# A change to a kernel

A Trainium2 kernel in Tile for eight cores. Each change is traced through the code before it is run; then its result is given, and at the end why.

## The inputs

From the reference program:

~~~python
D_MODEL = 1024
BATCH = 1
SEQ = 1024
DEPTH = 1
RET_HEADS = 4
RET_QK_DIM = D_MODEL // RET_HEADS
RET_V_DIM = 2 * RET_QK_DIM
RET_QK_WIDTH = RET_HEADS * RET_QK_DIM
RET_V_WIDTH = RET_HEADS * RET_V_DIM
RET_CHUNK = 128
ROPE_BASE = 10000.0
LRU_WIDTH = D_MODEL
LRU_BLOCK = 256
LRU_BLOCKS = LRU_WIDTH // LRU_BLOCK
LRU_CONV = 4
LRU_C = 8.0
FFN_HIDDEN = ((8 * D_MODEL // 3 + 255) // 256) * 256
FFN_CONV = 3
NORM_EPS = 1e-6
GN_EPS = 1e-5
IN_SIZES = (RET_QK_WIDTH, RET_QK_WIDTH, RET_V_WIDTH, RET_V_WIDTH, LRU_WIDTH, LRU_WIDTH, D_MODEL, D_MODEL)
IN_WIDTH = sum(IN_SIZES)
SPLIT_POINTS = [int(v) for v in np.cumsum(IN_SIZES)[:-1]]
kernel_name = "hybrid_retention_rglru_convffn"
_drawn_inputs = setup_float32
def setup_float32(seed: int = 0) -> dict:
    key = jax.random.key(0)
    ks = jax.random.split(key, 24)
    f = jnp.float32
    def nrm(k, shape, scale):
        return jax.random.normal(k, shape, f) * scale
    u = jax.random.uniform(ks[12], (DEPTH, LRU_WIDTH), f, 0.9, 0.999)
    a0 = u ** (1.0 / LRU_C)
    return {
        "x": nrm(ks[0], (BATCH, SEQ, D_MODEL), 1.0),
        "in_norm_g": 1.0 + nrm(ks[1], (DEPTH, D_MODEL), 0.02),
        "w_in": nrm(ks[2], (DEPTH, D_MODEL, IN_WIDTH), D_MODEL ** -0.5),
        "ret_gn_g": 1.0 + nrm(ks[3], (DEPTH, RET_V_WIDTH), 0.02),
        "w_ret_o": nrm(ks[4], (DEPTH, RET_V_WIDTH, D_MODEL), RET_V_WIDTH ** -0.5),
        "lru_conv_w": nrm(ks[5], (DEPTH, LRU_CONV, LRU_WIDTH), LRU_CONV ** -0.5),
        "lru_conv_b": nrm(ks[6], (DEPTH, LRU_WIDTH), 0.02),
        "lru_w_a": nrm(ks[7], (DEPTH, LRU_BLOCKS, LRU_BLOCK, LRU_BLOCK), LRU_BLOCK ** -0.5),
        "lru_b_a": nrm(ks[8], (DEPTH, LRU_BLOCKS, LRU_BLOCK), 0.02),
        "lru_w_i": nrm(ks[9], (DEPTH, LRU_BLOCKS, LRU_BLOCK, LRU_BLOCK), LRU_BLOCK ** -0.5),
        "lru_b_i": nrm(ks[10], (DEPTH, LRU_BLOCKS, LRU_BLOCK), 0.02),
        "lru_a_param": jnp.log(a0) - jnp.log1p(-a0),
        "w_rnn_o": nrm(ks[13], (DEPTH, LRU_WIDTH, D_MODEL), LRU_WIDTH ** -0.5),
        "w_out": nrm(ks[14], (DEPTH, D_MODEL, D_MODEL), D_MODEL ** -0.5),
        "ffn_norm_g": 1.0 + nrm(ks[15], (DEPTH, D_MODEL), 0.02),
        "w_up": nrm(ks[16], (DEPTH, D_MODEL, 2 * FFN_HIDDEN), D_MODEL ** -0.5),
        "ffn_conv_w": nrm(ks[17], (DEPTH, FFN_CONV, 2 * FFN_HIDDEN), FFN_CONV ** -0.5),
        "ffn_conv_b": nrm(ks[18], (DEPTH, 2 * FFN_HIDDEN), 0.02),
        "w_down": nrm(ks[19], (DEPTH, FFN_HIDDEN, D_MODEL), FFN_HIDDEN ** -0.5),
        "final_norm_g": 1.0 + nrm(ks[20], (D_MODEL,), 0.02),
    }
def setup_float32(seed=0):
    import zlib
    import numpy as np
    out = dict(_drawn_inputs(seed))
    spreads = {}
    factors = {'in_norm_g': 3.117,
     'ret_gn_g': 8.0,
     'lru_b_a': 54.286,
     'lru_b_i': 40.632,
     'ffn_norm_g': 11.371,
     'ffn_conv_b': 11.302,
     'final_norm_g': 8.7,
     'lru_conv_b': 3.65}
    for name, (base, spread) in spreads.items():
        noise = np.random.default_rng([zlib.crc32(name.encode()), seed]).standard_normal(out[name].shape)
        drawn = base * np.exp(spread * noise) if base else spread * noise
        out[name] = __import__('jax').numpy.asarray(drawn.astype(out[name].dtype))
    for name, factor in factors.items():
        out[name] = (out[name] * factor).astype(out[name].dtype)
    return out
def setup_inputs():
    return {k: jnp.asarray(v).astype(jnp.bfloat16) for k, v in setup_float32(0).items()}
~~~

## The kernel

This version passes the check below. Parts that the changes do not touch are left out, as marked.

~~~python
import numpy as np
import ml_dtypes
from contextlib import ExitStack
from concourse import mybir, bass
from concourse.libnrt import get_dma_mask_from_physical, logical_to_physical_core_id, PhysicalAddress
BF = mybir.dt.bfloat16
F32 = mybir.dt.float32
ACT = mybir.ActivationFunctionType
ALU = mybir.AluOpType
ET = mybir.EngineType
GROUPS = [list(range(8))]
HB = ("core_a", "core_b")
FH = 2816
FM = 2048
def input_shard_spec():
    return {
        "ret_gn_g": (None, HB),
        "lru_conv_w": (None, None, HB),
        "lru_conv_b": (None, HB),
        "lru_w_a": (None, HB, None, None),
        "lru_b_a": (None, HB, None),
        "lru_w_i": (None, HB, None, None),
        "lru_b_i": (None, HB, None),
        "lru_a_param": (None, HB),
    }
def peer_of(arm, rank):
    base = arm.logical - arm.logical % 8
    ph = logical_to_physical_core_id(base + rank, arm.node_id_4, trn_type="TRN2")
    return PhysicalAddress.from_phys(ph), get_dma_mask_from_physical(int(arm) % 128, ph)
def tables():
    j = np.arange(128, dtype=np.float32)
# ... lines 32 to 34 left out
    for r in range(8):
        h, half = r // 2, r % 2
        n = np.arange(512, dtype=np.float64)
        lg = np.log1p(-np.exp2(-5.0 - h))
        ang = ((n + 512 * half).astype(np.float32)[None, :] * inv[:, None].astype(np.float32)).astype(np.float64)
        dq = np.exp(lg * n)
        dk = np.exp(-lg * n) / 16.0
# ... lines 42 to 44 left out
        rot[r, :, 3] = np.sin(ang) * dk
        flg[r, :, 0] = 1.0 if half == 0 else 0.0
        flg[r, :, 1] = np.exp(lg * 512) if half == 0 else 0.0
    return rot.reshape(8, 128, 2048).astype(ml_dtypes.bfloat16), flg
def pair_send(tc, cc, sem, dst, src):
    for arm in tc.SwitchCoreId([ET.Pool], n=512):
        me = arm.logical % 8
        pa, mask = peer_of(arm, me ^ 1)
        cc.remote_dma_fused([
            bass.RemoteDMATransfer(
                dma_engine_mask=mask, srcs=[src], dsts=[bass.Dst(dst, rid=pa.rid, pnc=pa.pnc, write_sem=sem.sem)]
            )
        ])
    cc.wait_inc(sem, 16, acquire=[dst])
def kernel(tc, ins, outs):
    nc = tc.nc
    with ExitStack() as es:
        keep = es.enter_context(tc.tile_pool(name="keep", bufs=1))
        wpool = es.enter_context(tc.tile_pool(name="wp", bufs=8))
        psp = es.enter_context(tc.tile_pool(name="psp", bufs=8, space=bass.MemoryType.PSUM))
        R = {}
        R["halo"] = keep.tile([128, 2, 4], BF, name="halo_r")
        R["state"] = keep.tile([128, 2, 512], BF, name="state_r")
        R["carry"] = keep.tile([128, 2], F32, name="carry_r")
        R["z"] = keep.tile([128, 8, 512], BF, name="z_r")
        R["hz"] = keep.tile([128, 8, 256], BF, name="hz_r")
        R["mx"] = keep.tile([128, 2, 512], BF, name="mx_r")
        R["big"] = keep.tile([128, 2, 8, 516], BF, name="big")
        R["a"] = keep.tile([128, 4, 8, 128], BF, name="a_r")
        shared = [t[:] for t in R.values()]
        with tc.collective(replica_groups=GROUPS, shared_outs=shared, sems=19) as cc:
            with tc.manual_schedule(engines={ET.PE, ET.SP, ET.DVE, ET.Activation, ET.Pool}):
                body(tc, nc, ins, outs, cc, cc.sems, R, keep, wpool, psp)
def body(tc, nc, ins, outs, cc, S, R, keep, wpool, psp):
    V, A, G, T = nc.vector, nc.scalar, nc.gpsimd, nc.tensor
    mm = T.matmul
    ds = bass.ds
    x, w_in = ins["x"][0], ins["w_in"][0]
    mul, add, sub = ALU.mult, ALU.add, ALU.subtract
    def ps(shape=(128, 512), dt=F32):
        return psp.tile(list(shape), dt, tag="b", name="psb")
    rot_np, flg_np = tables()
    p_, f_ = np.arange(128)[:, None], np.arange(128)[None, :]
    cst_np = np.concatenate([np.eye(128, dtype=np.float32), (f_ >= p_).astype(np.float32)], axis=1).astype(ml_dtypes.bfloat16)
    rot_d = nc.inline_tensor(rot_np, name="rot_tab")
    flg_d = nc.inline_tensor(flg_np, name="flg_tab")
    cst_d = nc.inline_tensor(cst_np, name="cst_tab")
    s1 = tc.tile_pool(name="s1", bufs=1)
    s1p = s1.__enter__()
    wz = keep.tile([128, 512], BF, name="wz")
    V.memset(wz[:], 0.0)
    def warm(n):
        o = ps()
        for _ in range(n):
            mm(o[:], lhsT=wz[:, 0:128], rhs=wz[:], start=True, stop=True)
    def r2(shape, dt, name):
        return s1p.tile(shape, dt, tag="r2", bufs=9, name=name)
    def r4(shape, dt, name):
        return s1p.tile(shape, dt, tag="r4", bufs=4, name=name)
    cst = keep.tile([128, 256], BF, name="cst")
    A.dma_start(out=cst[:], in_=cst_d[:, :])
    gin = keep.tile([8, 128], BF, name="gin")
    G.dma_start(out=gin[:], in_=ins["in_norm_g"][0].rearrange("(a b) -> a b", b=128))
    A.preload_act_table_set("natural_log_exp_and_others")
    rix = {}
    def r128(ap):
        return ap.rearrange("(a b) -> a b", b=128)
    rowsA = s1p.tile([20, 128], BF, name="rowsA")
    pos = 0
    small = []
    for nm, ap, n in (
# ... lines 116 to 121 left out
    ):
        small.append((pos, n, ap))
        rix[nm] = pos
        pos += n
    pid = nc.partition_id()
    grp = pid // 2
    par = pid % 2
    flg = keep.tile([128, 2], F32, name="flg")
    ident, mask = cst[:, 0:128], cst[:, 128:256]
    xt = [r2([128, 1024], BF, f"xt{t}") for t in range(4)]
    def load_xt(e, t):
        e.dma_start(out=xt[t][:], in_=x[ds(par * 512 + t * 128, 128), :])
    load_xt(nc.sync, 0)
    load_xt(A, 1)
    load_xt(A, 2)
    def wt(name):
        return wpool.tile([128, 4096], BF, tag="W", name=name)
    def kpc(ap):
        return ap.rearrange("(k p) c -> p k c", p=128)
    def sload(dst, src):
        nc.sync.dma_start(out=dst, in_=src)
    def win(c0, n):
        return kpc(w_in[:, ds(c0, n)])
    v8 = lambda t: t.rearrange("p (k c) -> p k c", k=8)
    Wxk, Wv, Wqr, Wg = wt("Wxk"), wt("Wv"), wt("Wqr"), wt("Wg")
# ... lines 147 to 149 left out
    for kh in range(2):
        sload(w_xr[:, 4 * kh:4 * kh + 4], kpc(w_in[kh * 512:(kh + 1) * 512, ds(6144 + grp * 256, 256)]))
        if kh == 0:
            load_xt(nc.sync, 3)
    for i, (p0, n, ap) in enumerate(small):
        (G if i < 3 else A).dma_start(out=rowsA[p0:p0 + n, :], in_=ap)
    G.dma_start(out=flg[:], in_=flg_d[ds(pid, 1), :, :].rearrange("o p c -> (o p) c"))
    sload(w_k, win(1024 + grp * 256, 256))
    sload(w_v, win(2048 + grp * 512, 512))
    rot = s1p.tile([128, 4, 512], BF, name="rot")
    sload(rot[:].rearrange("p a b -> p (a b)"), rot_d[ds(pid, 1), :, :].rearrange("o p c -> (o p) c"))
    sload(w_q, win(grp * 256, 256))
    lw = s1p.tile([128, 2, 2, 256], BF, name="lw")
    sload(lw[:, 0], kpc(ins["lru_w_a"][0, 0]))
    sload(lw[:, 1], kpc(ins["lru_w_i"][0, 0]))
    sload(w_gr, win(7168 + grp * 256, 256))
    sload(w_g, win(4096 + grp * 512, 512))
    oc = ds(par * 512, 512)
    xo = keep.tile([128, 2, 1024], BF, name="xo")
    xoc = keep.tile([128, 2, 512], BF, name="xoc")
    gsink = keep.tile([128, 1], BF, name="gsink")
    def gate_on(src):
        A.activation(gsink[:], src, ACT.Copy)
    def gate(t):
        A.activation(t[:, 0:1], gsink[:], ACT.Copy, scale=0.0)
    def load_xo():
        gate(xo[:, 0])
        for a in range(2):
            sload(xo[:, a, :], x[ds(a * 512 + grp * 128, 128), :])
        sload(xoc[:], x[:, ds(par * 512, 512)].rearrange("(a n) c -> n a c", a=2)[ds(grp * 128, 128), :, :])
    def load_w(name, src):
        w = wt(name)
        gate(w)
        sload(v8(w[:]), src)
        return v8(w[:])
    onesw = keep.tile([128, 128], BF, name="onesw")
    V.memset(onesw[:], 1.0)
    eps5 = keep.tile([128, 1], F32, name="eps5")
    V.memset(eps5[:], 1e-5)
    m05 = keep.tile([128, 8], F32, name="m05")
    V.memset(m05[:], -0.5)
    onesb = keep.tile([128, 128], BF, name="onesb")
    V.memset(onesb[:], 1.0 / 512.0)
    ones32 = keep.tile([128, 128], F32, name="ones32")
    V.memset(ones32[:], 1.0)
    eps6 = keep.tile([128, 1], F32, name="eps6")
    V.memset(eps6[:], 1e-6)
    def rstd(dst, ss, n):
        tmp = keep.tile([128, 4], F32, tag="rstmp", bufs=4, name="rstmp")
        V.tensor_scalar(tmp[:, 0:n], ss, 1.0 / 1024.0, 1e-6, mul, add)
        G.tensor_tensor(dst, tmp[:, 0:n], m05[:, 0:n], ALU.pow)
    st = keep.tile([128, 16], F32, name="st")
    def sumsq(src, c, on_dve):
        junk = s1p.tile([128, 1024], BF, tag="junk", bufs=2, name="junk")
        if on_dve:
            V.scalar_tensor_tensor(junk[:], src, 1.0, src, mul, mul, accum_out=st[:, c:c + 1])
        else:
            A.activation(junk[:], src, ACT.Square, accum_out=st[:, c:c + 1])
    bigf = R["big"][:].rearrange("p h r f -> p (h r f)")
    hT = bigf[:, 0:4096].rearrange("p (k n) -> p k n", k=8)
    vsb = bigf[:, 4096:6144].rearrange("p (k n) -> p k n", k=4)
    kT = bigf[:, 6144:7168].rearrange("p (k n) -> p k n", k=2)
    qT = bigf[:, 7168:8192].rearrange("p (k n) -> p k n", k=2)
    warm(8)
    gp = ps((128, 8), BF)
    T.transpose(gp[:, 0:8], gin[:], ident[0:8, 0:8])
    ginT = keep.tile([128, 8], F32, name="ginT")
    V.tensor_copy(ginT[:], gp[:, 0:8])
    tps = [[ps((128, 4, 256), BF) for _ in range(2)] for _ in range(2)]
    o_xr = [ps(), ps()]
    def xT(t):
        for k in range(8):
            T.transpose(tps[t // 2][k % 2][:, k // 2, (t % 2) * 128:(t % 2 + 1) * 128], xt[t][:, k * 128:(k + 1) * 128], ident)
    def xT_ev(h):
        n = slice(h * 256, (h + 1) * 256)
        for k in range(8):
            if k % 2 == 0:
                V.tensor_scalar(hT[:, k, n], tps[h][0][:, k // 2, :], ginT[:, k:k + 1], None, mul)
            else:
                A.activation(hT[:, k, n], tps[h][1][:, k // 2, :], ACT.Copy, scale=ginT[:, k:k + 1])
    def xr_mm(h, k0, k1):
        n = slice(h * 256, (h + 1) * 256)
        for k in range(k0, k1):
            for c in range(2):
                mm(o_xr[c][:, n], lhsT=w_xr[:, k, c * 128:(c + 1) * 128], rhs=hT[:, k, n], start=(k == 0), stop=(k == 7), skip_group_check=True)
    xT(0)
    xT(1)
    sumsq(xt[0][:], 0, True)
    xT_ev(0)
    sumsq(xt[1][:], 1, True)
    sumsq(xt[2][:], 2, False)
    xr_mm(0, 0, 4)
    xT(2)
    xT(3)
    xr_mm(0, 4, 8)
    xT_ev(1)
    sumsq(xt[3][:], 3, True)
    xr_mm(1, 0, 8)
    A.activation(st[:, 8:12], st[:, 0:4], ACT.Ln, bias=eps6[:], scale=1.0 / 1024.0)
    A.activation(st[:, 8:12], st[:, 8:12], ACT.Exp, scale=-0.5)
    dgb = s1p.tile([128, 4, 128], BF, name="dgb")
    for t in range(4):
        V.tensor_scalar(dgb[:, t, :], ident, st[:, 8 + t:9 + t], None, mul)
    rsrow = s1p.tile([128, 512], BF, name="rsrow")
    def rowbc():
        o = ps()
        for t in range(4):
            mm(o[:, t * 128:(t + 1) * 128], lhsT=onesw[:], rhs=dgb[:, t, :], start=True, stop=True)
        A.activation(rsrow[:], o[:], ACT.Copy)
    def proj(w, cs, mid=None):
        o = [ps() for _ in cs]
        for k in range(8):
            for i, c in enumerate(cs):
                mm(o[i][:], lhsT=w[:, k, c * 128:(c + 1) * 128], rhs=hT[:, k, :], start=(k == 0), stop=(k == 7))
            if k == 3 and mid:
                mid()
        return o
    o_k = proj(w_k, (0, 1), rowbc)
    xrp = s1p.tile([128, 2, 516], BF, name="xrp")
    halo_s = s1p.tile([128, 2, 4], BF, name="halo_s")
    for c in range(2):
        V.tensor_tensor(xrp[:, c, 4:516], o_xr[c][:], rsrow[:], mul)
    V.tensor_scalar(halo_s[:], xrp[:, :, 512:516], flg[:, 0:1], None, mul)
    pair_send(tc, cc, S[0], R["halo"][:], halo_s[:])
    k_raw = r2([128, 2, 512], BF, "rraw")
    for c in range(2):
        V.tensor_tensor(k_raw[:, c, :], o_k[c][:], rsrow[:], mul)
    pp = ps((128, 24), BF)
    T.transpose(pp[:, 0:20], rowsA[:], ident[0:20, 0:20])
    prm = keep.tile([128, 20], F32, name="prm")
    V.tensor_copy(prm[:], pp[:, 0:20])
    def P(name, i=0):
        return prm[:, rix[name] + i:rix[name] + i + 1]
    accs = []
    for c in range(2):
        acc = r2([128, 512], F32, "cacc")
        A.activation(acc[:], xrp[:, c, 4:516], ACT.Identity, scale=P("convw", 6 + c), bias=P("convb", c))
        accs.append(acc)
    def rotary(raw, tab, oT):
        tmp = r4([128, 4, 512], BF, "rtmp")
        cs, sn = rot[:, tab, :], rot[:, tab + 1, :]
        V.tensor_tensor(tmp[:, 0], raw[:, 0], cs, mul)
        V.tensor_tensor(tmp[:, 1], raw[:, 1], sn, mul)
        V.tensor_tensor(oT[:, 0], tmp[:, 0], tmp[:, 1], sub)
        V.tensor_tensor(tmp[:, 2], raw[:, 0], sn, mul)
        V.tensor_tensor(tmp[:, 3], raw[:, 1], cs, mul)
        V.tensor_tensor(oT[:, 1], tmp[:, 2], tmp[:, 3], add)
    rotary(k_raw, 2, kT)
    sp = keep.tile([128, 12], F32, name="sp")
    apm = prm[:, rix["ap"]:rix["ap"] + 2]
    V.tensor_scalar(sp[:, 0:2], apm, -1.0, None, mul)
    V.tensor_tensor(sp[:, 2:4], apm, sp[:, 0:2], ALU.max)
    A.activation(sp[:, 2:4], sp[:, 2:4], ACT.Exp, scale=-1.0)
    A.activation(sp[:, 2:4], sp[:, 2:4], ACT.Ln, bias=1.0)
    V.tensor_scalar(sp[:, 0:2], sp[:, 0:2], 0.0, None, ALU.max)
    hb = keep.tile([128, 4], F32, name="hb")
    V.tensor_scalar(hb[:], prm[:, rix["ba"]:rix["ba"] + 4], 0.5, None, mul)
    V.tensor_tensor(sp[:, 0:2], sp[:, 0:2], sp[:, 2:4], add)
    for col, f in ((4, 4.0), (6, -4.0), (8, 4.0 * (1.0 + 2.0 ** -22)), (10, -8.0)):
        V.tensor_scalar(sp[:, col:col + 2], sp[:, 0:2], f, None, mul)
    def vproj(t):
        o = ps()
        for k in range(8):
            mm(o[:], lhsT=hT[:, k, t * 128:(t + 1) * 128], rhs=w_v[:, k, :], start=(k == 0), stop=(k == 7))
        vr = s1p.tile([128, 512], BF, tag="vr", bufs=4, name="vr")
        vs = s1p.tile([128, 2], F32, tag="vs", bufs=4, name="vs")
        A.activation(vr[:], o[:], ACT.Copy, scale=st[:, 8 + t:9 + t], accum_out=vs[:, 0:1])
        return vr, vs
    def vcentre(t, vr, vs):
        V.tensor_scalar(vs[:, 1:2], vs[:, 0:1], 1.0 / 512.0, None, mul)
        V.tensor_scalar(vsb[:, t, :], vr[:], vs[:, 1:2], None, sub)
    v0 = vproj(0)
    v1 = vproj(1)
    kn = s1p.tile([128, 4, 2, 128], BF, name="kn")
    tp = ps((128, 4, 2, 128), BF)
    for t in range(4):
        for c in range(2):
            T.transpose(tp[:, t, c, :], kT[:, c, t * 128:(t + 1) * 128], ident)
    A.activation(kn[:].rearrange("p a b c -> p (a b c)"), tp[:].rearrange("p a b c -> p (a b c)"), ACT.Copy)
    xc = s1p.tile([128, 2, 512], BF, name="xc")
    V.tensor_copy(xrp[:, :, 0:4], R["halo"][:])
    def conv(c):
        acc = accs[c]
        for j in range(3):
            dst = xc[:, c, :] if j == 2 else acc[:]
            V.scalar_tensor_tensor(dst, xrp[:, c, 1 + j:513 + j], P("convw", 2 * j + c), acc[:], mul, add)
    gate_on(R["halo"][:, 0, 0:1])
    load_xo()
    wm = [load_w(f"wm{i}", win(8192 + i * 1024 + par * 512, 512)) for i in range(2)]
    conv(0)
    vcentre(0, *v0)
    v2 = vproj(2)
    conv(1)
    vcentre(1, *v1)
    v3 = vproj(3)
    vcentre(2, *v2)
    vcentre(3, *v3)
    A.preload_act_table_set("exp_and_others")
    o_q = proj(w_q, (0, 1))
    q_raw = r2([128, 2, 512], BF, "rraw")
    for c in range(2):
        V.tensor_tensor(q_raw[:, c, :], o_q[c][:], rsrow[:], mul)
    for k in range(8):
        V.tensor_tensor(hT[:, k, :], hT[:, k, :], rsrow[:], mul)
    gates = []
    for c in range(2):
        pr, pi = ps(), ps()
        for gi, o in ((0, pr), (1, pi)):
            for k in range(2):
                mm(o[:], lhsT=lw[:, gi, k, c * 128:(c + 1) * 128], rhs=xc[:, k, :], start=(k == 0), stop=(k == 1))
        gates.append((pr, pi))
    tmps = []
    for c in range(2):
        pr, pi = gates[c]
        tr, ti, a, th = (r2([128, 512], F32, n) for n in ("tr", "ti", "la", "lth"))
        A.activation(tr[:], pr[:], ACT.Tanh, bias=hb[:, c:c + 1], scale=0.5)
        A.activation(ti[:], pi[:], ACT.Tanh, bias=hb[:, 2 + c:3 + c], scale=0.5)
        tmps.append((tr, ti, a, th))
    state_s = s1p.tile([128, 2, 512], BF, name="state_s")
    for c in range(2):
        o = ps()
        for t in range(4):
            mm(o[:], lhsT=kn[:, t, c, :], rhs=vsb[:, t, :], start=(t == 0), stop=(t == 3))
        A.activation(state_s[:, c, :], o[:], ACT.Copy, scale=flg[:, 1:2])
    pair_send(tc, cc, S[1], R["state"][:], state_s[:])
    gate_on(R["state"][:, 0, 0:1])
    w_rnn = load_w("w_rnn", kpc(ins["w_rnn_o"][0][:, oc]))
    w_ret = [load_w(f"w_ret{i}", kpc(ins["w_ret_o"][0][i * 1024:(i + 1) * 1024, oc])) for i in range(2)]
    w_out = wt("w_outt")
    w_out = v8(w_out[:])
    sload(w_out[:, 0:4, :], kpc(ins["w_out"][0][ds(par * 512, 512), oc]))
    sload(w_out[:, 4:8, :], kpc(ins["w_out"][0][ds(512 - par * 512, 512), oc]))
    for c in range(2):
        tr, ti, a, th = tmps[c]
        A.activation(th[:], tr[:], ACT.Tanh, bias=sp[:, 8 + c:9 + c], scale=sp[:, 4 + c:5 + c])
        A.activation(a[:], tr[:], ACT.Exp, bias=sp[:, 6 + c:7 + c], scale=sp[:, 6 + c:7 + c])
        A.activation(tr[:], tr[:], ACT.Exp, bias=sp[:, 10 + c:11 + c], scale=sp[:, 10 + c:11 + c])
    A.preload_act_table_set("sqrt_and_others")
    ub = s1p.tile([128, 2, 512], BF, name="ub")
    sq = s1p.tile([128, 2, 512], BF, name="sq")
    for c in range(2):
        tr, ti, a, th = tmps[c]
        V.scalar_tensor_tensor(ub[:, c, :], ti[:], 1.0, xc[:, c, :], add, mul)
        V.scalar_tensor_tensor(th[:], tr[:], 1.0, th[:], add, mul)
        A.activation(sq[:, c, :], th[:], ACT.Sqrt, scale=0.25)
    rotary(q_raw, 0, qT)
    hs0 = r4([128, 2, 512], F32, "hs0")
    hsb = r4([128, 2, 512], BF, "hsb")
    carry_s = s1p.tile([128, 2], F32, name="carry_s")
    for c in range(2):
        V.tensor_tensor(ub[:, c, :], ub[:, c, :], sq[:, c, :], mul)
        V.tensor_tensor_scan(hs0[:, c, :], tmps[c][2][:], ub[:, c, :], 0.0, mul, add)
        V.tensor_scalar(carry_s[:, c:c + 1], hs0[:, c, 511:512], flg[:, 0:1], None, mul)
    pair_send(tc, cc, S[2], R["carry"][:], carry_s[:])
    rowsB = keep.tile([44, 128], BF, name="rowsB")
    G.dma_start(out=rowsB[40:44, :], in_=r128(ins["ffn_norm_g"][0, ds(par * 512, 512)]))
    for i in range(2):
        bm, bx = i * FH + pid * 256, i * FH + FM + par * 384
        for t in range(5):
            src = bm + t * 128 if t < 2 else bx + (t - 2) * 128
            G.dma_start(out=rowsB[i * 20 + 3 * t:i * 20 + 3 * t + 3, :], in_=ins["ffn_conv_w"][0][:, ds(src, 128)])
        G.dma_start(out=rowsB[i * 20 + 15:i * 20 + 17, :], in_=r128(ins["ffn_conv_b"][0, ds(bm, 256)]))
        G.dma_start(out=rowsB[i * 20 + 17:i * 20 + 20, :], in_=r128(ins["ffn_conv_b"][0, ds(bx, 384)]))
    fing = keep.tile([128, 512], BF, name="fing")
    G.dma_start(out=fing[:], in_=ins["final_norm_g"][oc].partition_broadcast(128))
    gg = s1p.tile([128, 2, 512], BF, name="gg")
    A.preload_act_table_set("gelu_apprx_tanh_and_others")
    for c, o in enumerate(proj(w_gr, (0, 1))):
        A.activation(gg[:, c, :], o[:], ACT.Gelu_apprx_tanh)
    A.preload_act_table_set("silu_and_others")
    sg = r4([128, 4, 512], BF, "sg")
    for cs in ((0, 1), (2, 3)):
        for c, o in zip(cs, proj(w_g, cs)):
            A.activation(sg[:, c, :], o[:], ACT.Silu)
    hoT = keep.tile([128, 2, 8, 128], BF, name="hoT")
    own_tp = []
    def own_T():
        for a in range(2):
            tp = ps((128, 8, 128), BF)
            for k in range(8):
                T.transpose(tp[:, k, :], xo[:, a, k * 128:(k + 1) * 128], ident)
            if a == 0:
                V.tensor_tensor(hoT[:, a], tp[:], ginT[:].unsqueeze(2).to_broadcast([128, 8, 128]), mul)
            else:
                own_tp.append(tp)
    def own_ev():
        for k in range(8):
            A.activation(hoT[:, 1, k, :], own_tp[0][:, k], ACT.Copy, scale=ginT[:, k:k + 1])
    sT = s1p.tile([128, 2560], BF, name="sT")
    sTv = sT[:, 0:2048].rearrange("p (i n) -> p i n", i=4)
    sdg = sT[:].rearrange("p (i n) -> p i n", n=640)[:, :, 0:128]
    od, o0, o1 = ps((128, 4, 128)), ps(), ps()
    for i in range(4):
        for c in range(2):
            lhsT = kT[:, c, i * 128:(i + 1) * 128]
            mm(od[:, i, :], lhsT=lhsT, rhs=qT[:, c, i * 128:(i + 1) * 128], start=(c == 0), stop=(c == 1))
    for i, (o, b) in enumerate(((o0, 0), (o1, 0), (o1, 256))):
        w = 384 - i * 128
        for c in range(2):
            mm(o[:, b:b + w], lhsT=kT[:, c, i * 128:(i + 1) * 128], rhs=qT[:, c, (i + 1) * 128:512], start=(c == 0), stop=(c == 1))
    V.tensor_tensor(sdg, od[:], mask.unsqueeze(1).to_broadcast([128, 4, 128]), mul)
    A.activation(sTv[:, 0, 128:512], o0[:, 0:384], ACT.Copy)
    A.activation(sTv[:, 1, 256:512], o1[:, 0:256], ACT.Copy)
    A.activation(sTv[:, 2, 384:512], o1[:, 256:384], ACT.Copy)
    A.preload_act_table_set("natural_log_exp_and_others")
    own_T()
    hz = s1p.tile([128, 4, 2, 2, 128], BF, name="hz")
    for c in range(2):
        V.tensor_tensor_scan(hsb[:, c, :], tmps[c][2][:], ub[:, c, :], R["carry"][:, c:c + 1], mul, add)
    for c in range(2):
        V.tensor_tensor(hz[:, :, 0, c, :], hsb[:, c, :].rearrange("p (s j) -> p s j", j=128), gg[:, c, :].rearrange("p (s j) -> p s j", j=128), mul)
        V.tensor_copy(hz[:, :, 1, c, :], hz[:, :, 0, c, :])
    inc = cc.remote_dma_broadcast_einops(R["hz"][:], hz[:].rearrange("p g e c j -> p (g e) (c j)"), remote_sem=S[3], rearrange="R p S f -> S p R f")
    cc.wait_inc(S[3], inc, acquire=[R["hz"][:]])
    gate_on(R["carry"][:, 0:1])
    wup = wt("wup")
    gate(wup)
    wup = v8(wup[:])
    for i in range(2):
        sload(wup[:, :, i * 256:(i + 1) * 256], kpc(ins["w_up"][0][:, ds(i * FH + pid * 256, 256)]))
    wupx, wdn = [], []
    def load_upx(i):
        w = wt(f"wupx{i}")
        gate(w)
        wv = w[:, 0:3072].rearrange("p (k c) -> p k c", k=8)
        sload(wv, kpc(ins["w_up"][0][:, ds(i * FH + FM + par * 384, 384)]))
        wupx.append(wv)
    tz = r4([128, 4, 512], BF, "tz")
    osq = r4([128, 4, 512], BF, "osq")
    for c in range(4):
        o = ps()
        vc = slice(c * 128, (c + 1) * 128)
        for d in range(2):
            mm(o[:], lhsT=R["state"][:, d, vc], rhs=qT[:, d, :], start=(d == 0), stop=False, skip_group_check=True)
        for i in range(4):
            mm(o[:, i * 128:512], lhsT=vsb[:, i, vc], rhs=sTv[:, i, i * 128:512], start=False, stop=(i == 3), skip_group_check=True)
        A.activation(osq[:, c, :], o[:], ACT.Square)
        V.scalar_tensor_tensor(tz[:, c, :], o[:], P("gn", c), sg[:, c, :], mul, mul)
    stt = ps()
    for c in range(4):
        mm(stt[:], lhsT=onesb[:], rhs=osq[:, c, :], start=(c == 0), stop=(c == 3))
    lnv = r2([128, 512], F32, "lnv")
    rs = s1p.tile([128, 512], BF, name="rs")
    A.activation(lnv[:], stt[:], ACT.Ln, bias=eps5[:])
    A.activation(rs[:], lnv[:], ACT.Exp, scale=-0.5)
    zt = s1p.tile([128, 4, 2, 4, 128], BF, name="zt")
    for c in range(4):
        V.tensor_tensor(zt[:, :, 0, c, :], tz[:, c, :].rearrange("p (s j) -> p s j", j=128), rs[:].rearrange("p (s j) -> p s j", j=128), mul)
        if c < 2:
            A.activation(zt[:, :, 1, c, :], zt[:, :, 0, c, :], ACT.Copy)
        else:
            V.tensor_copy(zt[:, :, 1, c, :], zt[:, :, 0, c, :])
    A.preload_act_table_set("silu_and_others")
    own_ev()
    inc = cc.remote_dma_broadcast_einops(R["z"][:], zt[:].rearrange("p g e c j -> p (g e) (c j)"), remote_sem=S[4], rearrange="R p S f -> S p R f")
    cc.wait_inc(S[4], inc, acquire=[R["z"][:]])
    for a in range(2):
        sumsq(xo[:, a, :], 4 + a, True)
    rstd(st[:, 12:14], st[:, 4:6], 2)
    V.tensor_scalar(st[:, 14:16], st[:, 12:14], 0.5, None, mul)
    s1.__exit__(None, None, None)
    def load_dn(i):
        w = wt(f"wdn{i}")
        gate(w)
        wv = v8(w[:])
        if i < 2:
            src = ins["w_down"][0][0:FM, oc].rearrange("(r c) d -> c r d", c=256)[i * 128:(i + 1) * 128, :, :]
            for h in range(2):
                sload(wv[:, 4 * h:4 * h + 4], src[:, 4 * h:4 * h + 4, :])
        else:
            sload(wv[:, 0:6], kpc(ins["w_down"][0][FM:FH, oc]))
        wdn.append(wv)
    s2 = tc.tile_pool(name="s2", bufs=1)
    p2 = s2.__enter__()
    fst = keep.tile([128, 2, 20], F32, name="fst")
    ost = keep.tile([128, 2, 20], F32, name="ost")
    def hilo(dst, src):
        V.tensor_copy(dst[:, 0:1], src)
        V.tensor_tensor(dst[:, 1:2], src, dst[:, 0:1], sub)
    def ssum(buf, a):
        ss = R["big"][:, a, :, 512:514]
        V.tensor_reduce(buf[:, a, 0:4], ss.rearrange("p (g e) f -> p g e f", e=2), mybir.AxisListType.XY, add)
        rstd(buf[:, a, 4:8], buf[:, a, 0:4], 4)
    mth = p2.tile([128, 2, 2, 512], BF, name="mth")
    mrn = p2.tile([128, 2, 512], BF, name="mrn")
    mx = p2.tile([128, 2, 512], BF, name="mx")
    mxT = p2.tile([128, 2, 512], BF, name="mxT")
    x2b = p2.tile([128, 2, 512], BF, name="x2b")
    x2T = p2.tile([128, 2, 514], BF, name="x2T")
    junk = p2.tile([128, 512], BF, name="junk2")
    tmt = p2.tile([128, 2, 512], BF, name="tmt")
    mg = {}
    def mgate(a, i, k0=0, k1=8):
        if k0 == 0:
            mg[a, i] = ps()
        o = mg[a, i]
        for k in range(k0, k1):
            mm(o[:], lhsT=hoT[:, a, k, :], rhs=wm[i][:, k, :], start=(k == 0), stop=(k == 7))
        if k1 < 8:
            return
        A.activation(mth[:, a, i, :], o[:], ACT.Tanh, scale=st[:, 14 + a:15 + a])
    yn_o = {}
    def y_rnn(a, k0=0, k1=8):
        if k0 == 0:
            yn_o[a] = ps()
        o = yn_o[a]
        for kk in range(k0, k1):
            mm(o[:], lhsT=R["hz"][:, 2 * (kk // 2) + a, (kk % 2) * 128:(kk % 2 + 1) * 128], rhs=w_rnn[:, kk, :], start=(kk == 0), stop=(kk == 7))
        if k1 == 8:
            V.scalar_tensor_tensor(mrn[:, a, :], mth[:, a, 1, :], 1.0, o[:], add, mul)
    yr_o = {}
    def y_ret(a, k0=0, k1=16):
        if k0 == 0:
            yr_o[a] = ps()
        o = yr_o[a]
        for kk in range(k0, k1):
            mm(o[:], lhsT=R["z"][:, 2 * (kk // 4) + a, (kk % 4) * 128:(kk % 4 + 1) * 128], rhs=w_ret[kk // 8][:, kk % 8, :], start=(kk == 0), stop=(kk == 15))
        if k1 == 16:
            V.scalar_tensor_tensor(tmt[:, a, :], mth[:, a, 0, :], 1.0, o[:], add, mul)
            V.tensor_tensor(mx[:, a, :], tmt[:, a, :], mrn[:, a, :], add)
    def mix_T(a):
        tp = ps((128, 4, 128), BF)
        for k in range(4):
            T.transpose(tp[:, k, :], mx[:, a, k * 128:(k + 1) * 128], ident)
        V.tensor_scalar(mxT[:, a, :], tp[:].rearrange("p a b -> p (a b)"), 0.5, None, mul)
        pair_send(tc, cc, S[5 + a], R["mx"][:, a, :], mxT[:, a, :])
    def wout(a):
        o = ps()
        for kk in range(8):
            src = mxT if kk < 4 else R["mx"]
            mm(o[:], lhsT=src[:, a, (kk % 4) * 128:(kk % 4 + 1) * 128], rhs=w_out[:, kk, :], start=(kk == 0), stop=(kk == 7))
        V.tensor_tensor(x2b[:, a, :], o[:], xoc[:, a, :], add)
        A.activation(junk[:], x2b[:, a, :], ACT.Square, accum_out=fst[:, a, 8:9])
        hilo(x2T[:, a, 512:514], fst[:, a, 8:9])
    def x2_T(a):
        tp = ps((128, 4, 128), BF)
        for k in range(4):
            T.transpose(tp[:, k, :], x2b[:, a, k * 128:(k + 1) * 128], ident)
        V.tensor_tensor(x2T[:, a, 0:512].rearrange("p (a b) -> p a b", a=4), tp[:], prf[:, 40:44].unsqueeze(2).to_broadcast([128, 4, 128]), mul)
        inc = cc.remote_dma_broadcast_einops(R["big"][:, a, :, 0:514], x2T[:, a, :], remote_sem=S[7 + a], repeat="R p f -> S p R f")
        cc.wait_inc(S[7 + a], inc, acquire=[R["big"][:, a, :, 0:514]])
    prf = keep.tile([128, 44], F32, name="prf")
    def ffn_params():
        pp = ps((128, 44), BF)
        T.transpose(pp[:], rowsB[:], ident[0:44, 0:44])
        V.tensor_copy(prf[:], pp[:])
    def FW(i, j, t):
        c = i * 20 + 3 * t + j
        return prf[:, c:c + 1]
    def FB(i, t):
        c = i * 20 + 15 + t
        return prf[:, c:c + 1]
    u = p2.tile([128, 4, 1026], BF, name="u")
    V.memset(u[:, :, 0:2], 0.0)
    ux = p2.tile([128, 6, 258], BF, name="ux")
    xq = p2.tile([128, 8, 258], BF, name="xq")
    axg = p2.tile([128, 2, 2, 384], BF, name="axg")
    frs = p2.tile([128, 1026], F32, name="frs")
    V.memset(frs[:, 0:2], 0.0)
    rshl = p2.tile([128, 2, 2, 4], BF, name="rshl")
    def ffn_rs1(a):
        ssum(fst, a)
    def ffn_rs2(a):
        V.tensor_copy(rshl[:, a, 0, :], fst[:, a, 4:8])
        V.tensor_tensor(rshl[:, a, 1, :], fst[:, a, 4:8], rshl[:, a, 0, :], sub)
    def ffn_rs3(a):
        o = ps()
        for g in range(4):
            for n in range(2):
                mm(o[:, g * 128:(g + 1) * 128], lhsT=rshl[:, a, n, g:g + 1].to_broadcast([128, 128]), rhs=ident, start=(n == 0), stop=(n == 1))
        A.activation(frs[:, 2 + a * 512:514 + a * 512], o[:], ACT.Copy)
    up_o = {}
    def up_mm(a, i, t, k0=0, k1=8):
        if k0 == 0:
            up_o[a, i, t] = ps()
        o = up_o[a, i, t]
        c = i * 256 + t * 128
        h2 = R["big"][:, a, :, 0:512].rearrange("p (g e) (k j) -> p e k g j", e=2, k=4)
        for k in range(k0, k1):
            mm(o[:], lhsT=wup[:, k, c:c + 128], rhs=h2[:, k // 4, k % 4], start=(k == 0), stop=(k == 7))
        return o
    def taps1(uu, i, t):
        n = uu.shape[1] - 2
        y = p2.tile([128, 512], BF, tag="y", bufs=4, name="y")
        ya = p2.tile([128, 512], BF, tag="ya", bufs=4, name="ya")
        A.activation(y[:, 0:n], uu[:, 2:2 + n], ACT.Identity, bias=FB(i, t), scale=FW(i, 2, t))
        A.activation(ya[:, 0:n], uu[:, 1:1 + n], ACT.Copy, scale=FW(i, 1, t))
        return y, ya
    def u_of(a, i, t):
        return u[:, t * 2 + i, a * 512:a * 512 + 514]
    def u_ev(o, a, i, t):
        V.tensor_tensor(u_of(a, i, t)[:, 2:514], o[:], frs[:, 2 + a * 512:514 + a * 512], mul)
    def silu(g, n):
        sgt = p2.tile([128, 512], BF, tag="sgt", bufs=3, name="sgt")
        A.activation(sgt[:, 0:n], g[:, 0:n], ACT.Silu)
        return sgt
    def glu_send(a, t, at):
        q = a * 2 + t
        inc = cc.remote_dma_broadcast_einops(R["a"][:, q], at[:].rearrange("p g e j -> p (g e) j"), remote_sem=S[9 + q], rearrange="R p S f -> S p R f")
        cc.wait_inc(S[9 + q], inc, acquire=[R["a"][:, q]])
    def x_gather():
        b = R["big"][:, :, :, 0:512]
        v = b.rearrange("p h (x e) (k j) -> p (h x) e k j", e=2, k=4)[:, ds((grp * 2 + 7) % 8, 1), :, :, 126:128]
        V.tensor_copy(xq[:, :, 0:2].rearrange("p (e k) j -> p e k j", e=2), v.rearrange("p o e k j -> p (o e) k j"))
        w = b.rearrange("p h (q g e) (k j) -> p (h q) g e k j", g=2, e=2, k=4)
        for e in range(2):
            src = w[:, ds(grp, 1), :, e, :, :].rearrange("p o g k j -> p (o g) k j")
            dst = xq[:, 4 * e:4 * e + 4, 2:258].rearrange("p k (g j) -> p g k j", j=128)
            if e == 0:
                V.tensor_copy(dst, src)
            else:
                A.activation(dst, src, ACT.Copy)
    class Tile2:
        def __init__(self, kind, i, t):
            self.kind, self.i, self.t = kind, i, t
            self.n = 256 if kind == "x" else 512
            self.ft = t + 2 if kind == "x" else t
            self.uu = ux[:, t * 2 + i, :] if kind == "x" else u[:, t * 2 + i, kind * 512:kind * 512 + 514]
        def mm(self, k0=0, k1=8):
            if self.kind == "x":
                self.o = ps()
                for k in range(8):
                    mm(self.o[:, 0:258], lhsT=wupx[self.i][:, k, self.t * 128:(self.t + 1) * 128], rhs=xq[:, k, :], start=(k == 0), stop=(k == 7))
            else:
                self.o = up_mm(self.kind, self.i, self.t, k0, k1)
        def U(self):
            if self.kind == "x":
                V.tensor_tensor(self.uu, self.o[:, 0:258], frs[:, ds(grp * 256, 258)], mul)
            else:
                b = 2 + self.kind * 512
                V.tensor_tensor(self.uu[:, 2:514], self.o[:], frs[:, b:b + 512], mul)
            self.y, self.ya = taps1(self.uu, self.i, self.ft)
        def D1(self):
            n = self.n
            V.tensor_tensor(self.y[:, 0:n], self.y[:, 0:n], self.ya[:, 0:n], add)
        def D2(self):
            n = self.n
            self.yo = p2.tile([128, 512], BF, tag="yo", bufs=4, name="yo")
            V.scalar_tensor_tensor(self.yo[:, 0:n], self.uu[:, 0:n], FW(self.i, 0, self.ft), self.y[:, 0:n], mul, add)
            if self.i == 0:
                self.yo = silu(self.yo, n)
        def D3(self, gate_tile):
            gt = gate_tile.yo
            if self.kind == "x":
                self.at = p2.tile([128, 2, 2, 2, 128], BF, tag="atx", bufs=3, name="atx")
                dst = self.at[:, 0, :, 0, :]
            else:
                self.at = p2.tile([128, 4, 2, 128], BF, tag="at", bufs=2, name="at")
                dst = self.at[:, :, 0, :]
            n = self.n
            V.tensor_tensor(dst, gt[:, 0:n].rearrange("p (g j) -> p g j", j=128), self.yo[:, 0:n].rearrange("p (g j) -> p g j", j=128), mul)
        def D4(self, dve=False):
            at, j = self.at, self.t
            if self.kind == "x":
# ... lines 704 to 706 left out
                if j == 2:
                    cc.wait_inc(S[13], sum(xinc), acquire=[R["z"][:]])
                return
            if dve:
# ... lines 711 to 715 left out
    def ax_gather():
        for a in range(2):
            V.tensor_copy(axg[:, a], R["z"][:, ds(4 * a + (pid // 4) * 2, 2), 0:384])
    yb = p2.tile([128, 2, 516], BF, name="yb")
    yout = p2.tile([128, 2, 4, 1024], BF, name="yout")
    out = outs[0][0]
    dn = {}
    HC = {0: (0, 256, 512), 1: (0, 128, 256, 512)}
# ... lines 724 to 739 left out
    def down_ev0(h):
        o = dn[0, h]
        c0, c1 = HC[0][h:h + 2]
        if h == 0:
            V.tensor_tensor(yb[:, 0, 2 + c0:2 + c1], o[:], fing[:, c0:c1], mul)
            A.activation(junk[:, c0:c1], o[:], ACT.Square, accum_out=ost[:, 0, 8:9])
        else:
            A.activation(junk[:, c0:c1], o[:], ACT.Square, accum_out=ost[:, 0, 9:10])
            V.tensor_tensor(yb[:, 0, 2 + c0:2 + c1], o[:], fing[:, c0:c1], mul)
            V.tensor_tensor(yb[:, 0, 514:515], ost[:, 0, 8:9], ost[:, 0, 9:10], add)
            V.scalar_tensor_tensor(yb[:, 0, 515:516], ost[:, 0, 8:9], ost[:, 0, 9:10], yb[:, 0, 514:515], add, sub)
    def down_ev1(h):
        o = dn[1, h]
        c0, c1 = HC[1][h:h + 2]
        A.activation(junk[:, c0:c1], o[:], ACT.Square, accum_out=ost[:, 1, 8 + h:9 + h])
        V.tensor_tensor(yb[:, 1, 2 + c0:2 + c1], o[:], fing[:, c0:c1], mul)
        if h == 2:
            hilo(yb[:, 1, 514:516], ost[:, 1, 10:11])
        elif h == 0:
            V.tensor_tensor(yb[:, 1, 0:1], ost[:, 1, 8:9], ost[:, 1, 9:10], add)
            V.scalar_tensor_tensor(yb[:, 1, 1:2], ost[:, 1, 8:9], ost[:, 1, 9:10], yb[:, 1, 0:1], add, sub)
    def down_send(a, c0, c1, sem):
        inc = cc.remote_dma_broadcast_einops(R["big"][:, a, :, c0:c1], yb[:, a, c0:c1], remote_sem=sem, repeat="R p f -> S p R f")
        cc.wait_inc(sem, inc, acquire=[R["big"][:, a, :, c0:c1]])
    def ysum(a, dst, c0, c1):
        V.tensor_reduce(dst, R["big"][:, a, :, c0:c1].rearrange("p (g e) f -> p g e f", e=2), mybir.AxisListType.XY, add)
    def store1_a():
        ysum(0, ost[:, 0, 0:4], 514, 516)
        A.activation(ost[:, 0, 4:8], ost[:, 0, 0:4], ACT.Ln, bias=eps6[:], scale=1.0 / 1024.0)
        A.activation(ost[:, 0, 4:8], ost[:, 0, 4:8], ACT.Exp, scale=-0.5)
    def store1_b():
        ysum(1, ost[:, 1, 0:4], 514, 516)
        ysum(1, ost[:, 1, 12:16], 0, 2)
        V.tensor_tensor(ost[:, 1, 0:4], ost[:, 1, 0:4], ost[:, 1, 12:16], add)
        A.activation(ost[:, 1, 4:8], ost[:, 1, 0:4], ACT.Ln, bias=eps6[:], scale=1.0 / 1024.0)
        A.activation(ost[:, 1, 4:8], ost[:, 1, 4:8], ACT.Exp, scale=-0.5)
    def store2(a, gs, act=False, halves=False):
        for g in gs:
            for e0, e1 in ((0, 1), (1, 2)) if halves else ((0, 2),):
                src = R["big"][:, a, 2 * g + e0:2 * g + e1, 2:514]
                dst = yout[:, a, g, e0 * 512:e1 * 512].rearrange("p (e f) -> p e f", f=512)
                sc = ost[:, a, 4 + g:5 + g]
                if act:
                    A.activation(dst, src, ACT.Copy, scale=sc)
                else:
                    V.tensor_scalar(dst, src, sc, None, mul)
                r0 = a * 512 + g * 128
                (A if act else nc.sync).dma_start(out=out[r0:r0 + 128, e0 * 512:e1 * 512], in_=yout[:, a, g, e0 * 512:e1 * 512])
# ... lines 788 to 927 left out
~~~

## The check

Each version is built for the chip and then run in the instruction-level simulator with its race detector on. The run must end, and the outputs must be finite and agree with the reference within bounds. A version can fail by a data race, a semaphore race, a deadlock, NaN or inf, wrong values, a read of memory that it has not written, or a refusal by the build. The simulator fills memory that was never written with NaN and refuses most reads of bytes that still belong to an earlier tile. Tile gives a tile its slot at its first write; tiles of one tag take their slots in the order in which the code first writes them, while other ready work may be reordered; a deadlock over slots is found when the kernel is built.

## Change 1, to the kernel above

~~~diff
--- before.py
+++ after.py
@@ -14,6 +14,7 @@
 FM = 2048
 def input_shard_spec():
     return {
+        "x": (None, "hbm", None),
         "ret_gn_g": (None, HB),
         "lru_conv_w": (None, None, HB),
         "lru_conv_b": (None, HB),
@@ -56,6 +57,17 @@
             )
         ])
     cc.wait_inc(sem, 16, acquire=[dst])
+def pair_share(tc, cc, sem, dst, src):
+    for arm in tc.SwitchCoreId([ET.Pool], n=512):
+        me = arm.logical % 8
+        for to in (me ^ 1, me):
+            pa, mask = peer_of(arm, to)
+            cc.remote_dma_fused([
+                bass.RemoteDMATransfer(
+                    dma_engine_mask=mask, srcs=[src(me, to)], dsts=[bass.Dst(dst[:, me % 2], rid=pa.rid, pnc=pa.pnc, write_sem=sem.sem)]
+                )
+            ])
+    cc.wait_inc(sem, 32, acquire=[dst])
 def kernel(tc, ins, outs):
     nc = tc.nc
     with ExitStack() as es:
@@ -68,11 +80,13 @@
         R["carry"] = keep.tile([128, 2], F32, name="carry_r")
         R["z"] = keep.tile([128, 8, 512], BF, name="z_r")
         R["hz"] = keep.tile([128, 8, 256], BF, name="hz_r")
+        R["ho"] = keep.tile([128, 2, 8, 128], BF, name="ho_r")
+        R["xoc"] = keep.tile([128, 2, 512], BF, name="xoc_r")
         R["mx"] = keep.tile([128, 2, 512], BF, name="mx_r")
         R["big"] = keep.tile([128, 2, 8, 516], BF, name="big")
         R["a"] = keep.tile([128, 4, 8, 128], BF, name="a_r")
         shared = [t[:] for t in R.values()]
-        with tc.collective(replica_groups=GROUPS, shared_outs=shared, sems=19) as cc:
+        with tc.collective(replica_groups=GROUPS, shared_outs=shared, sems=21) as cc:
             with tc.manual_schedule(engines={ET.PE, ET.SP, ET.DVE, ET.Activation, ET.Pool}):
                 body(tc, nc, ins, outs, cc, cc.sems, R, keep, wpool, psp)
 def body(tc, nc, ins, outs, cc, S, R, keep, wpool, psp):
@@ -101,8 +115,14 @@
         return s1p.tile(shape, dt, tag="r2", bufs=9, name=name)
     def r4(shape, dt, name):
         return s1p.tile(shape, dt, tag="r4", bufs=4, name=name)
+    xt = [r2([128, 1024], BF, f"xt{t}") for t in range(4)]
+    def load_xt(e, t):
+        e.dma_start(out=xt[t][:], in_=x[t * 128:(t + 1) * 128, :])
+    load_xt(nc.sync, 0)
+    load_xt(A, 1)
     cst = keep.tile([128, 256], BF, name="cst")
     A.dma_start(out=cst[:], in_=cst_d[:, :])
+    load_xt(A, 2)
     gin = keep.tile([8, 128], BF, name="gin")
     G.dma_start(out=gin[:], in_=ins["in_norm_g"][0].rearrange("(a b) -> a b", b=128))
     A.preload_act_table_set("natural_log_exp_and_others")
@@ -128,12 +148,6 @@
     par = pid % 2
     flg = keep.tile([128, 2], F32, name="flg")
     ident, mask = cst[:, 0:128], cst[:, 128:256]
-    xt = [r2([128, 1024], BF, f"xt{t}") for t in range(4)]
-    def load_xt(e, t):
-        e.dma_start(out=xt[t][:], in_=x[ds(par * 512 + t * 128, 128), :])
-    load_xt(nc.sync, 0)
-    load_xt(A, 1)
-    load_xt(A, 2)
     def wt(name):
         return wpool.tile([128, 4096], BF, tag="W", name=name)
     def kpc(ap):
@@ -165,18 +179,11 @@
     sload(w_gr, win(7168 + grp * 256, 256))
     sload(w_g, win(4096 + grp * 512, 512))
     oc = ds(par * 512, 512)
-    xo = keep.tile([128, 2, 1024], BF, name="xo")
-    xoc = keep.tile([128, 2, 512], BF, name="xoc")
     gsink = keep.tile([128, 1], BF, name="gsink")
     def gate_on(src):
         A.activation(gsink[:], src, ACT.Copy)
     def gate(t):
         A.activation(t[:, 0:1], gsink[:], ACT.Copy, scale=0.0)
-    def load_xo():
-        gate(xo[:, 0])
-        for a in range(2):
-            sload(xo[:, a, :], x[ds(a * 512 + grp * 128, 128), :])
-        sload(xoc[:], x[:, ds(par * 512, 512)].rearrange("(a n) c -> n a c", a=2)[ds(grp * 128, 128), :, :])
     def load_w(name, src):
         w = wt(name)
         gate(w)
@@ -271,6 +278,7 @@
         V.tensor_tensor(xrp[:, c, 4:516], o_xr[c][:], rsrow[:], mul)
     V.tensor_scalar(halo_s[:], xrp[:, :, 512:516], flg[:, 0:1], None, mul)
     pair_send(tc, cc, S[0], R["halo"][:], halo_s[:])
+    pair_share(tc, cc, S[19], R["xoc"][:], lambda me, to: xt[me // 2][:, (to % 2) * 512:(to % 2 + 1) * 512])
     k_raw = r2([128, 2, 512], BF, "rraw")
     for c in range(2):
         V.tensor_tensor(k_raw[:, c, :], o_k[c][:], rsrow[:], mul)
@@ -334,7 +342,6 @@
             dst = xc[:, c, :] if j == 2 else acc[:]
             V.scalar_tensor_tensor(dst, xrp[:, c, 1 + j:513 + j], P("convw", 2 * j + c), acc[:], mul, add)
     gate_on(R["halo"][:, 0, 0:1])
-    load_xo()
     wm = [load_w(f"wm{i}", win(8192 + i * 1024 + par * 512, 512)) for i in range(2)]
     conv(0)
     vcentre(0, *v0)
@@ -372,6 +379,7 @@
             mm(o[:], lhsT=kn[:, t, c, :], rhs=vsb[:, t, :], start=(t == 0), stop=(t == 3))
         A.activation(state_s[:, c, :], o[:], ACT.Copy, scale=flg[:, 1:2])
     pair_send(tc, cc, S[1], R["state"][:], state_s[:])
+    pair_share(tc, cc, S[20], R["ho"][:], lambda me, to: hT[:, :, (me // 2) * 128:(me // 2 + 1) * 128])
     gate_on(R["state"][:, 0, 0:1])
     w_rnn = load_w("w_rnn", kpc(ins["w_rnn_o"][0][:, oc]))
     w_ret = [load_w(f"w_ret{i}", kpc(ins["w_ret_o"][0][i * 1024:(i + 1) * 1024, oc])) for i in range(2)]
@@ -421,20 +429,6 @@
     for cs in ((0, 1), (2, 3)):
         for c, o in zip(cs, proj(w_g, cs)):
             A.activation(sg[:, c, :], o[:], ACT.Silu)
-    hoT = keep.tile([128, 2, 8, 128], BF, name="hoT")
-    own_tp = []
-    def own_T():
-        for a in range(2):
-            tp = ps((128, 8, 128), BF)
-            for k in range(8):
-                T.transpose(tp[:, k, :], xo[:, a, k * 128:(k + 1) * 128], ident)
-            if a == 0:
-                V.tensor_tensor(hoT[:, a], tp[:], ginT[:].unsqueeze(2).to_broadcast([128, 8, 128]), mul)
-            else:
-                own_tp.append(tp)
-    def own_ev():
-        for k in range(8):
-            A.activation(hoT[:, 1, k, :], own_tp[0][:, k], ACT.Copy, scale=ginT[:, k:k + 1])
     sT = s1p.tile([128, 2560], BF, name="sT")
     sTv = sT[:, 0:2048].rearrange("p (i n) -> p i n", i=4)
     sdg = sT[:].rearrange("p (i n) -> p i n", n=640)[:, :, 0:128]
@@ -452,7 +446,6 @@
     A.activation(sTv[:, 1, 256:512], o1[:, 0:256], ACT.Copy)
     A.activation(sTv[:, 2, 384:512], o1[:, 256:384], ACT.Copy)
     A.preload_act_table_set("natural_log_exp_and_others")
-    own_T()
     hz = s1p.tile([128, 4, 2, 2, 128], BF, name="hz")
     for c in range(2):
         V.tensor_tensor_scan(hsb[:, c, :], tmps[c][2][:], ub[:, c, :], R["carry"][:, c:c + 1], mul, add)
@@ -500,13 +493,8 @@
         else:
             V.tensor_copy(zt[:, :, 1, c, :], zt[:, :, 0, c, :])
     A.preload_act_table_set("silu_and_others")
-    own_ev()
     inc = cc.remote_dma_broadcast_einops(R["z"][:], zt[:].rearrange("p g e c j -> p (g e) (c j)"), remote_sem=S[4], rearrange="R p S f -> S p R f")
     cc.wait_inc(S[4], inc, acquire=[R["z"][:]])
-    for a in range(2):
-        sumsq(xo[:, a, :], 4 + a, True)
-    rstd(st[:, 12:14], st[:, 4:6], 2)
-    V.tensor_scalar(st[:, 14:16], st[:, 12:14], 0.5, None, mul)
     s1.__exit__(None, None, None)
     def load_dn(i):
         w = wt(f"wdn{i}")
@@ -544,10 +532,10 @@
             mg[a, i] = ps()
         o = mg[a, i]
         for k in range(k0, k1):
-            mm(o[:], lhsT=hoT[:, a, k, :], rhs=wm[i][:, k, :], start=(k == 0), stop=(k == 7))
+            mm(o[:], lhsT=R["ho"][:, a, k, :], rhs=wm[i][:, k, :], start=(k == 0), stop=(k == 7))
         if k1 < 8:
             return
-        A.activation(mth[:, a, i, :], o[:], ACT.Tanh, scale=st[:, 14 + a:15 + a])
+        A.activation(mth[:, a, i, :], o[:], ACT.Tanh, scale=0.5)
     yn_o = {}
     def y_rnn(a, k0=0, k1=8):
         if k0 == 0:
@@ -578,7 +566,7 @@
         for kk in range(8):
             src = mxT if kk < 4 else R["mx"]
             mm(o[:], lhsT=src[:, a, (kk % 4) * 128:(kk % 4 + 1) * 128], rhs=w_out[:, kk, :], start=(kk == 0), stop=(kk == 7))
-        V.tensor_tensor(x2b[:, a, :], o[:], xoc[:, a, :], add)
+        V.tensor_tensor(x2b[:, a, :], o[:], R["xoc"][:, a, :], add)
         A.activation(junk[:], x2b[:, a, :], ACT.Square, accum_out=fst[:, a, 8:9])
         hilo(x2T[:, a, 512:514], fst[:, a, 8:9])
     def x2_T(a):
~~~

### Trace

**Step 1. Inventory.**
- `input_shard_spec`: `x` is split on its sequence axis by `"hbm"`.
- `pair_share`: per core, two transfers into `dst[:, me % 2]`, to the peer and to itself; wait for 32.
- `kernel`: new shared tiles `R["ho"]` [128,2,8,128] and `R["xoc"]` [128,2,512]; `sems` 19 to 21.
- `xt` moves up, loses its `par` offset; the `cst` load falls between loads 1 and 2.
- `xo`, `xoc`, `load_xo` go, with a gate write and three loads.
- `pair_share` on S[19] reads `xt[me // 2]`; on S[20] reads a slice of `hT`.
- `hoT`, `own_T`, `own_ev`, two PSUM tiles of tag `b`, two `sumsq`, one `rstd`, `st[:, 12:16]` go.
- `mgate` reads `R["ho"]` with `scale=0.5`; `wout` reads `R["xoc"]`.

**Step 2. Which rows of x does a core hold?** `lru_w_a` has four blocks, split by HB, and is read as `ins["lru_w_a"][0, 0]` beside weights at `grp * 256`. HB therefore follows `grp = pid // 2`, and the remaining factor of two is `pid % 2`, which is `par`. If `"hbm"` names that factor, the local x is [512,1024] with rows from `par * 512`. Then `x[t * 128:(t + 1) * 128, :]` for t = 0, 1, 3 reads local rows 0, 128 and 384, the global rows that the old code read. The Trainium skill (the architecture page) puts NC0 and NC1, NC2 and NC3 on one HBM stack, which suits the name. The mesh itself is not printed. The printed readers of the full x were `load_xt` and `load_xo`; the first is converted and the second is gone.

**Step 3. The moved definitions.** `xt` needs `r2`, `s1p` and `x`, all defined above its new place. `load_xt(nc.sync, 3)` still finds its function. `ident` is made from `cst` after the load is issued, and its transposes depend on that tile. First writes of tag `r2` stay xt0 to xt3, then `k_raw`, two `cacc`, `q_raw`, `tr`: nine slots. Nothing overtakes.

**Step 4. Does S[19] put the right bytes in `xoc`?** The old tile held, at index a, rows `a*512 + grp*128` and columns `par*512` on. Core 0 sends `xt[0][:, 512:1024]` to core 1 at index 0, and `xt[0][:, 0:512]` to itself at index 0. Core 1 sends `xt[0][:, 0:512]` to core 0 at index 1, and columns 512 on to itself at index 1. Core 0 ends with both indices at columns 0 to 511: global rows 0 to 127 and 512 to 639. Core 5 uses `xt[2]`, global rows 768 to 895, index 1, the old `a=1, grp=2`. Core 7 uses `xt[3]`, rows 896 to 1023. Shapes are [128,512] on both sides. Both halves are written on every core.

**Step 5. Does S[20] put the right values in `ho`?** Source `hT[:, :, g*128:(g+1)*128]` is [128,8,128], as is `dst[:, me % 2]`. Core 2 sends its columns 128 to 255 to cores 3 and 2 at index 0; core 3 fills index 1. So `ho[:, a]` is the transposed token block `a*512 + grp*128`, as `hoT` was. By then `V.tensor_tensor(hT[:, k, :], hT[:, k, :], rsrow[:], mul)` has run for k = 0 to 7, earlier in the code on the same bytes, so `ho` holds x times gain times rstd. The old gate held x times gain and used a scale of `0.5 * rstd`; the new one uses 0.5. The factor is neither lost nor doubled. The change is one extra bf16 rounding of rstd and of the product, as the `w_gr` and `w_g` projections already carry.

**Step 6. Semaphores.** S[19] and S[20] are indices 19 and 20 of 21, beyond the old range of 0 to 18. Each gets 16 from the peer and 16 from the core itself, in any order, and the wait is for 32, the full sum. The DMA page says that only the full count proves landing; here no partial value is waited on and no later increment shares the semaphore. Can two transfers fill one another's count? At 31 the wait still holds.

**Step 7. The sources' lifetime: `xt`.** `ti` of c = 0 is the tenth first write in `r2`, so a slot may come from an `xt`. The new reads add accessors in different arms, so the release of every `xt` must follow the switch. Tile's release depends on all accessors, and a conditional is scheduled as one unit. `at` with `bufs=2`, reused over broadcast sends, relies on the same tracking of a send's source. A slot cycle would need the share to await `tr` or `ti`; it awaits only halo traffic and `xt` loads.

**Step 8. Can a third core overwrite `hT` during the send?** `hT` lies in `R["big"]`, which every core later writes in `x2_T`. Core 6 broadcasts its x2 only after its wait on S[4], needing z from cores 0 and 1. Core 0's self send is covered by core 0's S[20] wait, its peer send by core 1's. Both calls stand before the z send in the code. The sends are in Pool arms, and if the wait is on Pool too, the order on the manually scheduled queue makes each z follow both waits. Then core 6's write follows the end of both reads. The builder's exact place for `wait_inc` is not printed; this is the tightest point.

**Step 9. Pool and deadlock.** The order is halo send, halo wait, xoc sends, wait 32; later state send, wait, ho sends, wait 32. Both cores of a pair run the same sequence and send before each wait. The halo needs `xrp` and `flg`, the ho send only `hT`; neither needs a Pool result behind it.

**Step 10. Removals.** Only `mgate` read columns 14 and 15 of `st`, and it no longer does; columns 12 and 13 were read only by the removed `V.tensor_scalar`. `gate(wm)` still follows `gate_on(R["halo"]...)`. PSUM loses two tiles, one held until `own_ev`; later tiles meet slots of older users, which frees them sooner. The `keep` pool loses 4096 + 2048 + 4096 bytes and gains 4096 + 2048, so space shrinks. `scale=0.5` is a legal immediate; `R["ho"][:, a, k, :]` is a contiguous [128,128] bf16 stationary operand; `R["xoc"]` pairs one SBUF input with one PSUM input on VectorE.

**Step 11. First reads.** `ho` is read in `mgate` and `xoc` in `wout`; both are acquired whole by the 32 waits earlier in the code. No unwritten byte remains.

**Step 12. Weighing.** No certain fault follows. The riskiest new access is the send from `hT` inside `big`; `cc.wait_inc(sem, 32, acquire=[dst])`, ahead of the z send, is the line that closes it. Remaining doubt lies in the `"hbm"` axis, per-arm sources and self-addressed transfers. The forecast is a pass.

Verdict before the run: it passes the check (chance of passing: 77 in 100).

### Result

The version was refused by the build.

~~~text
AssertionError: expected contiguous dims after the partition dim: ap=[[8256, 128], [512, 8], [1, 128]]
~~~

## Trying a fix

The build refuses an access pattern that is not contiguous after its partition dimension. 8256 is the partition step of `R["big"]` (2 × 8 × 516 elements). `[512, 8], [1, 128]` are the eight k rows of `hT`, 128 tokens taken of each 512; contiguity would need a step of 128. That is the source of `pair_share` on S[20], the line that sets it off. The old `hoT` was a separate tile. The other operands pass: each `xt` half is a run of 512, `R["xoc"][:, me % 2]` is one run, and `R["ho"][:, me % 2]` has steps 128 and 1. The repair must supply the same scaled token block as one contiguous run. VectorE can pack it at `grp * 128`, since `grp` equals `me // 2`; a register-held slice of this kind already feeds `x_gather`. Packing the source leaves the destination and its readers untouched.

~~~diff
--- before.py
+++ after.py
@@ -380,5 +380,7 @@
         A.activation(state_s[:, c, :], o[:], ACT.Copy, scale=flg[:, 1:2])
     pair_send(tc, cc, S[1], R["state"][:], state_s[:])
-    pair_share(tc, cc, S[20], R["ho"][:], lambda me, to: hT[:, :, (me // 2) * 128:(me // 2 + 1) * 128])
+    ho_s = s1p.tile([128, 8, 128], BF, name="ho_s")
+    V.tensor_copy(ho_s[:], hT[:, :, ds(grp * 128, 128)])
+    pair_share(tc, cc, S[20], R["ho"][:], lambda me, to: ho_s[:])
     gate_on(R["state"][:, 0, 0:1])
     w_rnn = load_w("w_rnn", kpc(ins["w_rnn_o"][0][:, oc]))
~~~

`ho_s` has steps 128 and 1, so the refused shape is gone. It adds 2048 bytes per partition to `s1`, while `keep` shrank by 4096. The copy follows the `rsrow` products on VectorE and precedes the work behind z, so no peer's x2 write reaches `hT` before it is read; the send no longer reads `big`. What remains is what the refusal may have hidden: self-addressed transfers, sources that differ by arm, and the `"hbm"` axis. Chance of passing: 77 in 100.

The patched version passed the check.

The pass confirms that the packed source is accepted, and that the self-addressed transfers, the sources chosen by arm and the `"hbm"` axis hold in the simulator; the patched version was not run on a chip. The patch cures the fault for the check and keeps the whole change. It gives up 2048 bytes per partition in `s1` and puts one VectorE copy before the send. No other printed source has gaps.

## Why change 1 failed

The deciding rule comes from the builder's assertion: after the partition dimension, the source handed to this transfer must merge into one contiguous run. A matching shape is not enough.

Before the change nothing on this path was subject to the rule. `hoT` was filled on each core by `own_T` and `own_ev`, whose compute instructions may stride, and no transfer read `hT`. The patch restores that division: `V.tensor_copy` takes the strided read, and the transfer sees only `ho_s[:]`.

On a chip. The build refuses this version, so no program exists and nothing reaches a chip.

The trace in hindsight. Step 5 went wrong. It wrote "Source `hT[:, :, g*128:(g+1)*128]` is [128,8,128], as is `dst[:, me % 2]`" and compared shapes only, although the `rearrange` that makes `hT` shows rows far wider than the slice. The printed `pair_send` sources `halo_s[:]`, `state_s[:]`, `carry_s[:]` and `mxT[:, a, :]` are each one run, so `hT` was the first gapped source among the printed calls that reach `remote_dma_fused`.

Step 8 also reasoned falsely: it let `cc.wait_inc` hold the z send. By default that call executes nothing and holds no engine; this core's later accesses of the `acquire=` buffers wait. Step 9's chain of Pool waits fails for the same reason, and so does step 12's claim that the `wait_inc` ahead of the z send closes the risk. Step 12's "No certain fault follows" was false as well, since the source passed in step 5 is refused on every build. So step 8 did not order the peers' later writes into `R["big"]` after the `hT` sends; no run tested that. The patched version has no such send: a VectorE copy reads `hT`, ahead of the VectorE work that z needs.

To carry over. When a change hands a new SBUF source to `remote_dma_fused`, write out its access pattern with strides and check that the dimensions after the partition merge into one run. A slice that takes only part of each row of a multi-row view does not, though its shape matches the destination.
